# Trunk of mixer, cross-attention and feed-forward sublayers over 1024 tokens

A Trainium2 kernel in Tile, and a series of changes to it. Each change is traced through the code, then its result is given.

The kernel runs six sublayers (`mix0`, `xa0`, `ffn0`, `mix1`, `xa1`, `ffn1`) over 1024 tokens in eight tiles of 128, with activations kept between sublayers in DRAM tiles and in the normalised, transposed `hn` tiles. Most matrix products are done as three matmuls on high and low parts that `split` makes on the scalar, vector or gpsimd engine, while some use plain F32 operands directly. Almost all SBUF tiles share one tag `u` with `UNITS` slots, and most weights arrive through `fetch`, which loads a `raw` tile (three slots) and splits it into a `u` pair. The generator `mem_kv` computes the cross-attention keys and values of both layers in steps that `side` takes in the chunk loop and between the attention steps of `mix0`. Tile places every semaphore and gives slots in the order of first writes, so the slot counts decide whether the kernel can be built.

## The inputs

The reference program's inputs, by name, type and shape:

~~~text
x: float32 [1, 1024, 1024]
mem: float32 [1, 256, 1024]
positions: int32 [1, 1024]
g_mix_pre: float32 [2, 1024]
g_mix_post: float32 [2, 1024]
g_xattn_pre: float32 [2, 1024]
g_xattn_post: float32 [2, 1024]
g_mem: float32 [2, 1024]
g_ffn_pre: float32 [2, 1024]
g_ffn_post: float32 [2, 1024]
ev_w_in: float32 [1, 1024, 1968]
ev_g_q: float32 [1, 256]
ev_w_uq: float32 [1, 256, 768]
ev_g_kv: float32 [1, 128]
ev_w_ukv: float32 [1, 128, 1024]
ev_w_gate: float32 [1, 16, 256]
ev_b_gate: float32 [1, 256]
ev_g_gla: float32 [1, 128]
ev_w_out: float32 [1, 1024, 1024]
od_w_in: float32 [1, 1024, 2048]
od_conv_w: float32 [1, 4, 1024]
od_conv_b: float32 [1, 1024]
od_w_q: float32 [1, 4, 256, 256]
od_w_k: float32 [1, 4, 256, 256]
od_w_v: float32 [1, 4, 256, 256]
od_w_gates: float32 [1, 3072, 8]
od_b_gates: float32 [1, 8]
od_g_hnorm: float32 [1, 1024]
od_skip: float32 [1, 1024]
od_w_out: float32 [1, 1024, 1024]
xa_w_q: float32 [2, 1024, 1024]
xa_w_k: float32 [2, 1024, 1024]
xa_w_v: float32 [2, 1024, 1024]
xa_w_o: float32 [2, 1024, 1024]
ffn_w1: float32 [2, 1024, 4096]
ffn_w2: float32 [2, 4096, 1024]
~~~

## The kernel

This version passes the check below. Parts that the changes do not touch are left out, as marked.

~~~python
import math
from contextlib import ExitStack, contextmanager
import concourse.bass as bass
import concourse.tile as tile
from concourse import mybir
F32 = mybir.dt.float32
F32R = mybir.dt.float32r
I32 = mybir.dt.int32
U8 = mybir.dt.uint8
AF = mybir.ActivationFunctionType
ALU = mybir.AluOpType
AX = mybir.AxisListType
P = 128
D = 1024
S = 1024
NT = S // P
HALF = 512
EPS = 1e-6
NEG = -1.0e30
LEVELS = (64, 32, 16, 8, 4, 2, 1)
STAGES = ("mem", "mix0", "xa0", "ffn0", "mix1", "xa1", "ffn1")
UNITS = 45
RAW = 3
SIDE = (1, 3, 5, 7, 9, 11, 13)
def half_cols(half):
    return slice(half * HALF, half * HALF + HALF)
def tok_cols(i):
    return slice((i % 4) * P, (i % 4) * P + P)
class Stream:
    def __init__(self, k, srcs, ahead, lo_eng="dve"):
        self.k, self.srcs, self.ahead, self.lo_eng = k, list(srcs), ahead, lo_eng
        self.got, self.n = [], 0
    def fill(self, upto):
        while len(self.got) < min(upto, len(self.srcs)):
            self.got.append(self.k.fetch(self.srcs[len(self.got)], self.lo_eng))
    def next(self):
        self.fill(self.n + 1 + self.ahead)
        r = self.got[self.n]
        self.got[self.n] = None
        self.n += 1
        return r
class Trunk:
    def __init__(self, tc, T, out, stages=STAGES):
        self.tc, self.nc, self.T, self.out = tc, tc.nc, T, out
        self.stages = stages
    def u(self, shape, dt=F32, name="u"):
        return self.up.tile(shape, dt, tag="u", name=name)
    def sm(self, shape, dt=F32, name="s", bufs=2):
        return self.sp.tile(shape, dt, tag=name, name=name, bufs=bufs)
    def t2(self):
        return self.sm([P, 512], name="t2", bufs=3)
    def p1(self, name="p1"):
        return self.pp1.tile([P, 512], F32, tag="p1", name=name)
    def p2(self, name="p2"):
        return self.pp2.tile([P, 2, 512], F32, tag="p2", name=name)
    def parts(self, shape, name):
        return self.u(shape, F32R, name + "h"), self.u(shape, F32R, name + "l")
    @contextmanager
    def psum(self, n1, n2):
        PS = bass.MemoryType.PSUM
        with ExitStack() as es:
            if n1:
                self.pp1 = es.enter_context(self.tc.tile_pool(name=f"ps1_{self.npool}", bufs=n1, space=PS, reuse_waits="tile"))
            if n2:
                self.pp2 = es.enter_context(self.tc.tile_pool(name=f"ps2_{self.npool}", bufs=n2, space=PS, reuse_waits="tile"))
            self.npool += 1
            yield
    def const(self, name):
        src = self.T[name]
        t = self.cp.tile(list(src.shape), F32, name="c_" + name)
        self.nc.sync.dma_start(t, src)
        return t
    def dram(self, name, shape):
        return self.dp.tile(shape, F32, tag=name, name=name)
    def split(self, hi, lo, src, hi_eng="act", lo_eng="dve"):
        nc = self.nc
        if hi_eng == "act":
            nc.scalar.activation(hi, src, AF.Copy)
        elif hi_eng == "dve":
            nc.vector.tensor_copy(hi, src)
        else:
            nc.gpsimd.tensor_copy(hi, src)
        e = nc.vector if lo_eng == "dve" else nc.gpsimd
        e.tensor_tensor(lo, src, hi.bitcast(F32), ALU.subtract)
    def acc3(self, out, terms):
        n = len(terms)
        for i, ((lh, ll), (rh, rl)) in enumerate(terms):
            self.nc.tensor.matmul(out, lh, rh, start=i == 0, stop=False)
            self.nc.tensor.matmul(out, lh, rl, start=False, stop=False)
            self.nc.tensor.matmul(out, ll, rh, start=False, stop=i == n - 1)
    def fetch(self, src, lo_eng="dve"):
        raw = self.rp.tile([P, 1024], F32, tag="raw", name="raw")
# ... lines 93 to 105 left out
    def prefetch(self, n):
        if self.after is not None:
            self.W = self.stream_of(self.after)
            self.W.fill(n)
    def take(self, sub):
        W = self.W or self.stream_of(sub)
        self.W = None
        return W
    def rstd(self, dst, src):
        self.nc.gpsimd.tensor_scalar(dst, src, EPS, None, ALU.add)
        self.nc.gpsimd.tensor_tensor(dst, dst, self.mhalf[:dst.shape[0], :dst.shape[-1]], ALU.pow)
    def bcast_row(self, row):
        return row.broadcast_to([P, row.shape[-1]])
    def load_gain(self, row):
        g = self.u([P, D], F32, "gain")
        self.nc.sync.dma_start(g, self.bcast_row(row))
        return g
    def hn_tiles(self, half):
        if self.hn[half] is None:
            self.hn[half] = [self.parts([P, 2, HALF], "hn") for _ in range(4)]
    def hn_rhs(self, k, half):
        h, l = self.hn[half][k // 2]
        return h[:, k % 2, :], l[:, k % 2, :]
    def hn_lhs(self, k, i):
        h, l = self.hn[i // 4][k // 2]
        return h[:, k % 2, tok_cols(i)], l[:, k % 2, tok_cols(i)]
    def transpose_hn(self, hn, i):
        nc = self.nc
        self.hn_tiles(i // 4)
        for g in range(2):
            ps = self.p1("tp")
            for q in range(4):
                k = 4 * g + q
                nc.tensor.transpose(ps[:, q * P:(q + 1) * P], hn[:, k * P:(k + 1) * P], self.ident)
            v = ps.rearrange("p (a c) -> p a c", c=P)
            for q in range(2):
                h, l = self.hn[i // 4][2 * g + q]
                self.split(h[:, :, tok_cols(i)], l[:, :, tok_cols(i)], v[:, 2 * q:2 * q + 2, :])
    def norm_pre(self, h, gpre, hn=None):
        nc = self.nc
        st = self.sm([P, 2], name="st", bufs=6)
        hn = self.u([P, D], F32, "hn") if hn is None else hn
        nc.scalar.activation(hn, h, AF.Square, scale=1.0 / 32, accum_out=st[:, 0:1])
        self.rstd(st[:, 1:2], st[:, 0:1])
        nc.vector.scalar_tensor_tensor(hn, h, st[:, 1:2], gpre, ALU.mult, ALU.mult)
        return hn
    def open_tail(self):
        self.hn = [None, None]
        return [None if g is None else self.load_gain(g) for g in self.g_rows]
    def tail(self, i, y, gpost, gpre):
        nc = self.nc
        st = self.sm([P, 2], name="st", bufs=6)
# ... lines 158 to 169 left out
    def flush(self, keep=0):
        while len(self.late) > keep:
            self.late.pop(0)()
    def side(self, n=1):
        for _ in range(n):
            if self.memory is not None and next(self.memory, None) is None:
                self.memory = None
# ... lines 177 to 190 left out
    def feature_major(self, w, half, name):
        ps = self.p1(name)
        self.acc3(ps, [(tuple(x[:, k * P:(k + 1) * P] for x in w), self.hn_rhs(k, half)) for k in range(8)])
        return ps
    def logsig(self, dst, src, bias, tmp):
# ... lines 196 to 198 left out
        nc.scalar.activation(tmp, tmp, AF.Ln, bias=1.0)
        nc.vector.tensor_scalar(dst, src, bias, 0.0, ALU.add, ALU.min)
        nc.gpsimd.tensor_tensor(dst, dst, tmp, ALU.subtract)
    def silu(self, dst, src, tmp):
        nc = self.nc
        nc.vector.tensor_scalar(tmp, src, -80.0, None, ALU.max)
        nc.scalar.activation(tmp, tmp, AF.Exp, scale=-1.0)
        nc.scalar.activation(tmp, tmp, AF.Ln, bias=1.0)
        nc.scalar.activation(tmp, tmp, AF.Exp, scale=-1.0)
        nc.vector.tensor_tensor(dst, src, tmp, ALU.mult)
    def run(self):
        tc = self.tc
        self.npool, self.W, self.late = 0, None, []
        with tc.tile_pool(name="const", bufs=1) as self.cp, \
             tc.tile_pool(name="small", bufs=2) as self.sp, \
             tc.tile_pool(name="units", bufs=UNITS) as self.up, \
             tc.tile_pool(name="raw", bufs=RAW) as self.rp, \
             tc.tile_pool(name="dram", bufs=1, space=bass.MemoryType.DRAM) as self.dp:
            self.body()
    def body(self):
        nc, T = self.nc, self.T
        st = self.stages
        subs = [s for s in st if s != "mem"]
        hs = [T["x"]] + [self.dram(f"h{j}", [S, D]) for j in range(len(subs) - 1)] + [self.out]
        names = {"mix": ("g_mix_pre", "g_mix_post"), "xa": ("g_xattn_pre", "g_xattn_post"), "ffn": ("g_ffn_pre", "g_ffn_post")}
        def gain(sub, post):
            return T[names[sub[:-1]][post]][int(sub[-1]):int(sub[-1]) + 1, :]
        self.ident = self.const("ident")
        self.mhalf = self.cp.tile([P, 8], F32, name="mhalf")
        nc.gpsimd.memset(self.mhalf, -0.5)
        self.eps = self.cp.tile([P, 1], F32, name="eps")
        nc.gpsimd.memset(self.eps, EPS)
        self.hn = [None, None]
        self.after = subs[0]
        if "mix0" not in st:
            nc.scalar.preload_act_table_set("natural_log_exp_and_others")
        with self.psum(4, 2):
            gpre = []
            def norm_x(i):
                if not gpre:
                    gpre.append(self.load_gain(gain(subs[0], 0)))
                h = self.u([P, D], F32, "h")
                nc.sync.dma_start(h, T["x"][i * P:(i + 1) * P, :])
                self.transpose_hn(self.norm_pre(h, gpre[0]), i)
            for i in range(NT):
                if i < 4:
                    norm_x(i)
                else:
                    self.late.append(lambda i=i: norm_x(i))
            self.prefetch(3)
            self.memory = self.mem_kv() if "mem" in st else None
        for n, sub in enumerate(subs):
            self.after = None if sub == subs[-1] else subs[n + 1]
            self.g_rows = (gain(sub, 1), None if self.after is None else gain(self.after, 0))
            self.src, self.dst = hs[n], hs[n + 1]
            l = int(sub[-1])
            if sub == "mix0":
                self.mix0()
            elif sub == "mix1":
                self.mix1()
            elif sub[:2] == "xa":
                self.xattn(l)
            else:
                self.ffn(l)
    @staticmethod
    def ffn_order():
        order = [("u", 0), ("u", 1)]
        for j in range(2, 32, 2):
            order += [("u", j), ("u", j + 1), ("d", j - 2), ("d", j - 1)]
        return order[:-1] + [("d", 29), ("d", 30), ("d", 31)]
    def ffn(self, l):
        nc = self.nc
        with self.psum(4, 2):
            W = self.take(f"ffn{l}")
# ... lines 273 to 287 left out
            def down(js, tails=None):
                ws = [W.next() for _ in js]
                hs = [hid.pop(j) for j in js]
                for i in range(NT):
                    c = slice(i * P, (i + 1) * P)
                    y = self.out_proj(lambda k: (hs[k][0][:, c], hs[k][1][:, c]), ws)
                    self.flush(2)
                    if not acc or len(acc) <= i:
                        acc.append(self.u([P, D], F32, "acc"))
                        nc.vector.tensor_copy(acc[i], y)
                    else:
                        nc.vector.tensor_tensor(acc[i], acc[i], y, ALU.add)
                    if tails:
                        if i == NT - 1:
                            del ws[:], hs[:]
                        if i == 0:
                            self.prefetch(3)
                        self.tail(i, acc[i], *tails)
                        acc[i] = None
            up([0, 1])
            for j in range(2, 32, 2):
                up([j, j + 1])
                down([j - 2, j - 1] if j < 30 else [28])
            down([29, 30, 31], self.open_tail())
    def mem_kv(self):
        nc, T = self.nc, self.T
        layers = sorted({int(s[-1]) for s in self.stages if s[:2] == "xa"})
        self.kv = {}
        for l in layers:
            kv = self.dram(f"kv{l}", [4, P, 1024])
            g = self.load_gain(T["g_mem"][l:l + 1, :])
            W = Stream(self, [T["xa_w_k"][l, j] for j in range(8)] + [T["xa_w_v"][l, j] for j in range(8)], 2, "pool")
            mt = [self.parts([P, 4, 256], "mt") for _ in range(2)]
            for m in range(2):
                t = self.u([P, D], F32, "mem")
                nc.sync.dma_start(t, T["mem"][m * P:(m + 1) * P, :])
                n = self.norm_pre(t, g)
                del t
                for gq in range(2):
                    ps = self.p1("tp")
                    for q in range(4):
                        k = 4 * gq + q
                        nc.tensor.transpose(ps[:, q * P:(q + 1) * P], n[:, k * P:(k + 1) * P], self.ident)
                    c = slice(m * P, m * P + P)
                    self.split(mt[gq][0][:, :, c], mt[gq][1][:, :, c], ps.rearrange("p (a c) -> p a c", c=P))
            del n
            yield True
            def mem(k, c=slice(None)):
                return tuple(x[:, k % 4, c] for x in mt[k // 4])
            for head in range(4):
                kt = self.u([P, 512], F32, "kt")
                ps = self.p1("kp").rearrange("p (a b) -> p a b", b=256)
                for e in range(2):
                    w = W.next()
                    self.acc3(ps[:, e, :], [(tuple(x[:, k * P:(k + 1) * P] for x in w), mem(k)) for k in range(8)])
                nc.scalar.activation(kt, ps.rearrange("p a b -> p (a b)"), AF.Copy)
                nc.sync.dma_start(kv[head, :, :512], kt)
                yield True
            for head in range(4):
                kt = self.u([P, 512], F32, "kt")
                ps = self.p1("vp").rearrange("p (a b) -> p a b", b=256)
                w = [W.next() for _ in range(2)]
                for m in range(2):
                    self.acc3(ps[:, m, :], [(mem(k, slice(m * P, m * P + P)), tuple(x[:, k % 4 * 256:k % 4 * 256 + 256] for x in w[k // 4])) for k in range(8)])
                del w
                nc.scalar.activation(kt, ps.rearrange("p a b -> p (a b)"), AF.Copy)
                nc.sync.dma_start(kv[head, :, 512:], kt)
                if head == 3:
                    self.kv[l] = kv
                yield True
    def xattn(self, l):
        nc, T = self.nc, self.T
        sc = 1.0 / 16
        W = self.take(f"xa{l}")
        ws, q, oT, pend = [], {}, {}, {}
        def proj(head, half):
            qh, ql = self.parts([P, 2, HALF], "q")
            for e in range(2):
                j = 2 * head + e
                if len(ws) <= j:
                    ws.append(W.next())
                ps = self.feature_major(ws[j], half, "q")
                self.split(qh[:, e, :], ql[:, e, :], ps)
# ... lines 371 to 373 left out
        def scores(head, half):
            qh, ql = q.pop((head, half))
            kv = self.fetch(self.kv[l][head])
            st = self.sm([P, 16], name="stx", bufs=4)
            pt = self.u([P, 4, 256], F32, "prob")
# ... lines 379 to 394 left out
        def values(head, half):
            pt, kv = pend.pop((head, half))
            ph, pl = self.parts([P, 2, HALF], "pt")
            for m in range(2):
                ps = self.p1("pT")
                for i in range(4):
                    nc.tensor.transpose(ps[:, i * P:(i + 1) * P], pt[:, i, m * P:(m + 1) * P], self.ident)
                self.split(ph[:, m, :], pl[:, m, :], ps)
            oh, ol = self.parts([P, 2, HALF], "o")
            for e in range(2):
                ps = self.p1("pv")
                self.acc3(ps, [(tuple(t[:, 512 + m * 256 + e * P:][:, :P] for t in kv), (ph[:, m, :], pl[:, m, :])) for m in range(2)])
                self.split(oh[:, e, :], ol[:, e, :], ps)
            oT[head, half] = (oh, ol)
# ... lines 409 to 439 left out
    def rope_tables(self):
# ... lines 441 to 473 left out
        self.tc.add_manual_dep(pre.ins, last.ins.name, mybir.DependencyInfo(mybir.DependencyClass.NoSync, mybir.DependencyReason.DATA), reason="table set")
    def mix0(self):
# ... lines 476 to 481 left out
        lmask = self.cp.tile([P, len(LEVELS), P], U8, name="lmask")
# ... lines 483 to 486 left out
        ggla = self.cp.tile([P, P], F32, name="ggla")
        nc.sync.dma_start(ggla, self.bcast_row(T["g_gla"]))
        ones = self.cp.tile([P, P], F32, name="ones")
        nc.gpsimd.memset(ones, 1.0)
        W = self.take("mix0")
# ... lines 492 to 494 left out
        def four(x):
            return bass.AP(x.tensor, x.offset, [list(x.ap[0]), [0, 2], [0, 2], [1, P]])
        def heads(x):
            return x.rearrange("p r (a b) -> p r a b", b=P)
        with self.psum(4, 2):
            QK = [self.u([P, 2, 2, 256], F32, "qk") for _ in range(4)]
# ... lines 501 to 535 left out
        def tok(i, ws, ps):
            for k in range(8):
                lh, ll = self.hn_lhs(k, i)
                wh, wl = ws[k // 2]
                c = half_cols(k % 2)
                mm(ps, lh, wh[:, c], start=k == 0, stop=False)
                mm(ps, lh, wl[:, c], start=False, stop=False)
                mm(ps, ll, wh[:, c], start=False, stop=k == 7)
        def sel(t, c, off, aps):
            a = t[:, c % 2, :, :]
            return bass.AP(a.tensor, a.offset + off, [list(a.ap[0])] + aps)
# ... lines 547 to 553 left out
        with self.psum(2, 3):
# ... lines 555 to 558 left out
            def gate(c):
# ... lines 560 to 564 left out
                nc.gpsimd.tensor_tensor(s4, s4, ggla.unsqueeze(1).broadcast_to([P, 4, P]), ALU.mult)
            def intra(c):
                front[c] = self.u([P, 2, 512], F32, "gbuf")
                at = front[c][:, 1, :].rearrange("p (r x) -> p r x", r=2)
                qk, b = QK[c // 2], Bu[c // 2]
                kc, qc = qk[:, c % 2, 0, :], qk[:, c % 2, 1, :]
                nc.vector.tensor_tensor(heads(at), gram(kc, qc), four(self.ident), ALU.mult)
                lev = [self.u([P, 4, 256], F32, "lev") for _ in range(2)]
                for li, h in enumerate(LEVELS):
                    nb = 256 // (2 * h)
                    pat = [[2 * h, nb], [256 + h, 2], [1, h]]
                    e = lev[li // 4][:, li % 4, :]
                    ev = e.rearrange("p (n t h) -> p n t h", t=2, h=h)
                    nc.gpsimd.tensor_tensor(ev, sel(b, c, 0, pat), sel(b, c, h - 1, [[2 * h, nb], [256, 2], [0, h]]), ALU.subtract)
                    nc.scalar.activation(e, e, AF.Exp, scale=1.0 / 16)
                    nc.vector.tensor_tensor(ev, ev, sel(qk, c, 0, pat), ALU.mult)
                    nc.vector.copy_predicated(heads(at), four(lmask[:, li, :]), gram(e, e))
# ... lines 582 to 631 left out
            def latent_in(j):
# ... lines 633 to 637 left out
                nc.sync.dma_start(lat[j], t)
            def latent(src, gain, n):
                part = []
                for j in src:
                    part.append(self.u([P, S], F32, "lat"))
                    nc.sync.dma_start(part[-1], lat[j])
                res = [self.parts([P, S], "lat") for _ in part]
                for half in range(2):
# ... lines 646 to 654 left out
                    for a, x in enumerate(part):
                        nc.vector.scalar_tensor_tensor(x[:, c], x[:, c], gain[:, a:a + 1], rs, ALU.mult, ALU.mult)
                        self.split(res[a][0][:, c], res[a][1][:, c], x[:, c])
                return res
            def rope():
                t = [self.u([P, S], F32, "rope") for _ in range(2)]
                for a in range(2):
                    nc.sync.dma_start(t[a], self.rope[a])
                return t
            def rope_keys():
                pe, kr = self.u([P, S], F32, "pe"), self.u([P, S], F32, "kr")
                nc.sync.dma_start(pe, lat[0])
                cs, sn = rope()
                nc.vector.tensor_tensor(pe[0:32, :], pe[0:32, :], cs[0:32, :], ALU.mult)
                nc.vector.tensor_tensor(pe[32:64, :], pe[32:64, :], sn[32:64, :], ALU.mult)
                nc.scalar.activation(kr[0:32, :], pe[32:64, :], AF.Copy)
                nc.vector.tensor_tensor(kr[64:96, :], pe[0:32, :], kr[0:32, :], ALU.add)
                for b in range(2):
                    self.split(kk[b][0][64:96, :], kk[b][1][64:96, :], kr[64:96, :], lo_eng="pool")
            intra(0)
            gv = [self.u([P, 2, 512], F32, "gv") for _ in range(4)]
            for i in range(NT):
                ps = self.p1("gv")
                tok(i, wv, ps)
                nc.scalar.activation(gv[i // 2][:, i % 2, :], ps, AF.Copy)
            del wv
            wr = [W.next() for _ in range(4)]
            for c in range(NT):
                if c < NT - 1:
                    intra(c + 1)
                gate(c)
                if c < 3:
                    latent_in(c + 1)
                elif c < 5:
                    self.side(2)
                elif c == 5:
                    kn = latent((3,), gkv, 128)[0]
                elif c == 6:
                    qn = latent((1, 2), gq, 256)
                else:
                    kk = [self.parts([96, S], "k") for _ in range(2)]
                    rope_keys()
# ... lines 697 to 699 left out
        with self.psum(4, 2):
# ... lines 701 to 709 left out
            def uq(grp, t, half):
                ps = self.p1("uq")
                self.acc3(ps, [(tuple(w[:, t * 256 + k * P:t * 256 + k * P + P] for w in wuq[grp]), tuple(x[:, half_cols(half)] for x in qn[k])) for k in range(2)])
                return ps
            def group(grp):
# ... lines 715 to 717 left out
                for half in range(2):
# ... lines 719 to 721 left out
                    nc.vector.tensor_tensor(x[:, c], uq(grp, 0, half), cs[:, c], ALU.mult)
                    nc.gpsimd.tensor_tensor(x[:, c], x[:, c], t2, ALU.add)
                qpe[grp] = self.parts([P, S], "qpe")
                self.split(*qpe[grp], x, lo_eng="pool")
                V[grp] = [self.parts([P, 4, 256], "V") for _ in range(2)]
                for i in range(NT):
                    ps = self.p1("V")
                    t = slice(i * P, (i + 1) * P)
# ... lines 730 to 754 left out
            def scores(pair, b, r):
                N = 256 * (r + 1)
# ... lines 757 to 761 left out
                for a in range(2):
# ... lines 763 to 770 left out
                    for n in range(nch):
# ... lines 772 to 776 left out
                        if last:
                            mm(ps[:, n, w - 256:w], unit, cmask[:, a, :], start=False, stop=True)
                    st = self.sm([P, 4], name="sta", bufs=6)
                    nc.vector.tensor_reduce(st[:, 0:1], v, AX.XY, ALU.max, negate=True)
                    nc.gpsimd.tensor_scalar(st[:, 1:2], st[:, 0:1], asc, None, ALU.mult)
                    p = pt[:, 0:N] if r > 1 else pt[:, a, 0:N]
                    nc.scalar.activation(p.rearrange("p (a b) -> p a b", a=nch), v, AF.Exp, bias=st[:, 1:2], scale=asc, accum_out=st[:, 2:3])
                    nc.vector.reciprocal(st[:, 3:4], st[:, 2:3])
                    nc.vector.tensor_scalar(p, p, st[:, 3:4], None, ALU.mult)
                    pts.append(p)
                probs[pair, b, r] = pts
            def turn(pair, b, r):
                pts = probs.pop((pair, b, r))
                probs[pair, b, r] = xs = []
                for jp in range(r + 1):
                    tp = self.p1("pT").rearrange("p (j a q) -> p j a q", j=2, a=2)
                    for jj in range(2):
                        for a in range(2):
                            nc.tensor.transpose(tp[:, jj, a, :], pts[a][:, (2 * jp + jj) * P:(2 * jp + jj + 1) * P], self.ident)
                    x = self.u([P, 2, 2, 256], F32R, "pTs")
                    self.split(x[:, 0], x[:, 1], tp.rearrange("p j a q -> p j (a q)"))
                    xs.append(x)
            def values(pair, b, r):
                xs = probs.pop((pair, b, r))
                vc = slice((2 * pair + b) % 4 * 64, (2 * pair + b) % 4 * 64 + 64)
                for half in range(2):
                    if (pair // 2, half) not in aT:
                        aT[pair // 2, half] = self.parts([P, 2, HALF], "aT")
                po = self.p1("pv")
                for j in range(2 * r + 2):
                    x, jj = xs[j // 2], j % 2
                    vh, vl = (t[:, j % 4, vc] for t in V[pair // 2][j // 4])
                    mm(po[0:64, :256], vh, x[:, 0, jj, :], start=j == 0, stop=False)
                    mm(po[0:64, :256], vh, x[:, 1, jj, :], start=False, stop=False)
                    mm(po[0:64, :256], vl, x[:, 0, jj, :], start=False, stop=j == 2 * r + 1)
                ah, al = aT[pair // 2, r // 2]
                w = slice((r % 2) * 256, (r % 2) * 256 + 256)
                self.split(ah[64 * b:64 * b + 64, pair % 2, w], al[64 * b:64 * b + 64, pair % 2, w], po[0:64, :256])
            seq = [(pair, b, r) for pair in range(4) for b in range(2) for r in range(4)]
            for n, (pair, b, r) in enumerate(seq):
                if n % 16 == 0:
                    group(pair // 2)
                if n % 8 == 0:
                    pair_q(pair)
                    pair_k(pair)
                scores(*seq[n])
                if n % 16 in SIDE:
                    self.side()
                if n > 1:
                    values(*seq[n - 2])
                if n:
                    turn(*seq[n - 1])
            values(*seq[-2])
            turn(*seq[-1])
            values(*seq[-1])
            del kk, kn, qn, wkv, cm, cmr, cmask, unit
            for d in (wuq, qpe, V, qs, probs):
                d.clear()
        with self.psum(4, 2):
            wo = [self.fetch(T["w_out0"][k]) for k in range(8)]
            tails = self.open_tail()
            for i in range(NT):
                c = tok_cols(i)
                g, gh = self.u([P, 4, P], F32, "g"), self.u([P, 2, 4, P], F32R, "gT")
                nc.sync.dma_start(g.rearrange("p a b -> p (a b)"), gd[i])
                self.split(gh[:, 0], gh[:, 1], g)
                def ops(k):
                    if k >= 4:
                        return gh[:, 0, k - 4, :], gh[:, 1, k - 4, :]
                    t = aT[k // 2, i // 4]
                    return t[0][:, k % 2, c], t[1][:, k % 2, c]
                y = self.out_proj(ops, wo)
                self.flush(1)
                if i == NT - 1:
                    del wo[:]
                    aT.clear()
                    self.prefetch(3)
                self.tail(i, y, *tails)
    def mix1(self):
        nc, T = self.nc, self.T
        mm = nc.tensor.matmul
        cw, cb = self.const("conv_w"), self.const("conv_b")
        gh, skip = self.const("g_hnorm"), self.const("skip")
        bgt = self.const("b_gates")
        tmask = self.const("tmask")
        W = self.take("mix1")
        qd, kd, xd, zd = (self.dram(n, [NT, P, 8, P]) for n in ("qd", "kd", "xd", "zd"))
        vd = self.dram("vd", [NT, P, 4, 256])
        def put(dst, half, head, t):
            for e in range(2):
                nc.sync.dma_start(dst[4 * half:4 * half + 4, :, 2 * head + e, :].rearrange("c p t -> p c t"),
                                  t[:, e, :].rearrange("p (c t) -> p c t", t=P))
        with self.psum(6, 1):
# ... lines 870 to 873 left out
            def weights(head):
                wv, wT = self.u([P, 1024], F32, "wvraw"), self.u([P, 2, 512], F32, "wqkT")
                nc.sync.dma_start(wv, T["w_v"][head])
                nc.sync.dma_start(wT.rearrange("p a b -> p (a b)"), T["w_qkT"][head])
                wqk = self.fetch(T["w_qk"][head])
                x = self.u([P, 2, 512], F32R, "wvs")
                wvs = (x[:, 0], x[:, 1])
                self.split(wvs[0], wvs[1], wv[:, :512])
                fold = self.u([36, 2, 256], F32, "fold")
                for a in range(2):
                    ps = self.p1("fold")
                    srcs = [(2, wv[:, 512:])] if a else [(0, wT[:, 0, :]), (1, wT[:, 1, :])]
                    ops = [(m, w, et) for m, w in srcs for et in range(2)]
                    for i, (m, w, et) in enumerate(ops):
                        mm(ps[:36, :256], wg[:, head * 6 + m * 2 + et, :], w[:, et * 256:et * 256 + 256], start=i == 0, stop=i == len(ops) - 1)
                    nc.scalar.activation(fold[:, a, :], ps[:36, :256], AF.Copy)
                ps = self.p1("foldT")
                for a in range(2):
                    for dt in range(2):
                        nc.tensor.transpose(ps[:, (2 * a + dt) * 36:(2 * a + dt) * 36 + 36], fold[:, a, dt * P:(dt + 1) * P], self.ident[:36, :36])
                gf = self.u([P, 2, 4, 36], F32R, "gf")
                self.split(gf[:, 0], gf[:, 1], ps[:, :144].rearrange("p (a b) -> p a b", b=36))
                return wqk, wvs, gf
            def front(head):
                w2 = [W.next() for _ in range(2)]
                xm = [self.u([P, S + 3], F32, "xm") for _ in range(2)]
                for e in range(2):
                    nc.gpsimd.memset(xm[e][:, 0:3], 0.0)
                xs, xcs = {}, {}
                for half in range(2):
                    if half:
                        self.flush()
                    h0 = half * HALF
                    xs[half] = self.parts([P, 2, HALF], "xm")
                    xc = self.u([P, 2, HALF], F32, "xc")
                    for e in range(2):
                        j = 2 * head + e
                        ps = self.feature_major(w2[e], half, "xm")
                        x = xm[e][:, 3 + h0:3 + h0 + HALF]
                        nc.scalar.activation(x, ps, AF.Copy)
                        self.split(xs[half][0][:, e, :], xs[half][1][:, e, :], x, lo_eng="pool")
                        y = xc[:, e, :]
                        nc.vector.tensor_scalar(y, xm[e][:, h0:h0 + HALF], cw[:, j, 0:1], cb[:, j:j + 1], ALU.mult, ALU.add)
                        for tap in range(1, 4):
                            nc.vector.scalar_tensor_tensor(y, xm[e][:, h0 + tap:h0 + tap + HALF], cw[:, j, tap:tap + 1], y, ALU.mult, ALU.add)
                        self.silu(y, y, self.t2())
                    xcs[half] = xc
                heads[head] = (weights(head), xs, xcs)
            def back(head):
                (wqk, wvs, gf), xs, xcs = heads.pop(head)
                for half in range(2):
                    c = half_cols(half)
                    xc = xcs[half]
                    xh, xl = self.parts([P, 2, HALF], "xc")
                    self.split(xh, xl, xc)
                    for e in range(2):
                        j = 2 * head + e
                        nc.gpsimd.tensor_scalar(xc[:, e, :], xc[:, e, :], skip[:, j:j + 1], None, ALU.mult)
                    put(xd, half, head, xc)
                    ps = self.p1("gates")
                    self.acc3(ps[:36, :], [((gf[:, 0, e, :], gf[:, 1, e, :]), (xh[:, e, :], xl[:, e, :])) for e in range(2)]
                              + [((gf[:, 0, 2 + e, :], gf[:, 1, 2 + e, :]), tuple(x[:, e, :] for x in xs[half])) for e in range(2)])
                    if head == 0:
                        nc.scalar.activation(gacc[:, c], ps[:36, :], AF.Copy)
                    else:
                        nc.vector.tensor_tensor(gacc[:, c], ps[:36, :], gacc[:, c], ALU.add)
                    for m, dst in ((0, qd), (1, kd)):
                        t = self.u([P, 2, HALF], F32, "qkt")
                        for e in range(2):
                            ps = self.p1("qk")
                            self.acc3(ps, [(tuple(w[:, m * 512 + k * 256 + e * P:m * 512 + k * 256 + e * P + P] for w in wqk), (xh[:, k, :], xl[:, k, :])) for k in range(2)])
                            nc.scalar.activation(t[:, e, :], ps, AF.Copy, scale=1.0 if m else 1.0 / 16)
                        put(dst, half, head, t)
                    t = self.u([P, 4, 256], F32, "vt")
# ... lines 948 to 960 left out
            R = self.u([P, S], F32, "R")
            nc.gpsimd.memset(R, 0.0)
            reset = self.u([4, S], F32, "reset")
            nc.sync.dma_start(reset, T["reset1"])
            row = [self.u([4, S], F32, f"row{i}") for i in range(5)]
            ig, lf, m, b, tmp = row
            def chunks(t):
                return t.rearrange("p (c t) -> p c t", t=P)
            nc.scalar.activation(tmp, gacc[32:36, :], AF.Abs, bias=bgt[32:36, :])
            nc.scalar.activation(tmp, tmp, AF.Exp, scale=-1.0)
            nc.scalar.activation(tmp, tmp, AF.Ln, bias=1.0)
            nc.vector.tensor_scalar(lf, gacc[32:36, :], bgt[32:36, :], 0.0, ALU.add, ALU.min)
            nc.vector.tensor_scalar(ig, gacc[0:4, :], bgt[0:4, :], None, ALU.add)
            nc.vector.tensor_tensor(lf, lf, tmp, ALU.subtract)
            nc.vector.tensor_tensor_scan(m, lf, ig, 0.0, ALU.add, ALU.max)
            nc.vector.tensor_tensor_scan(b, reset, lf, 0.0, ALU.mult, ALU.add)
            x, y = lf, ig
            nc.vector.tensor_tensor(x, b, m, ALU.subtract)
            nc.vector.tensor_tensor(y, ig, b, ALU.subtract)
            mp, xe = self.sm([4, 8], name="mp", bufs=1), self.sm([4, 8], name="xe", bufs=1)
            nc.gpsimd.memset(mp, 0.0)
            nc.vector.tensor_copy(mp[:, 1:8], chunks(m)[:, 0:7, P - 1])
            nc.vector.tensor_copy(xe, chunks(x)[:, :, P - 1])
            nc.vector.tensor_copy(R[0:4, :], y)
            nc.scalar.activation(R[32:36, :], m, AF.Exp, scale=-1.0)
            nc.vector.tensor_tensor(chunks(tmp), chunks(y), xe.unsqueeze(2).broadcast_to([4, 8, P]), ALU.add)
            nc.scalar.activation(R[64:68, :], tmp, AF.Exp)
            nc.vector.tensor_tensor(chunks(b), chunks(x), mp.unsqueeze(2).broadcast_to([4, 8, P]), ALU.add)
            nc.scalar.activation(b, b, AF.Exp)
            xu = self.dram("xu", [NT, 2, 4, P])
            nc.sync.dma_start(xu[:, 0].rearrange("c h t -> h c t"), chunks(x))
            nc.sync.dma_start(xu[:, 1].rearrange("c h t -> h c t"), chunks(b))
            del row, ig, lf, m, b, tmp, x, y, gacc, reset
            for head in range(4):
                w2 = [W.next() for _ in range(2)]
                for half in range(2):
                    sz = self.u([P, 2, HALF], F32, "sz")
                    for e in range(2):
                        ps = self.feature_major(w2[e], half, "z")
                        self.silu(sz[:, e, :], ps, self.t2())
                    put(zd, half, head, sz)
            del w2, sz
        self.hn = [None, None]
        mT = {}
        with self.psum(8, 0):
            C = [self.u([P, 2, 257], F32, "C") for _ in range(4)]
            ch = {}
            def within(c):
                qc, kc = self.u([P, 8, P], F32, "qc"), self.u([P, 8, P], F32, "kc")
                va = self.u([P, 4, 257], F32, "va")
                bx = self.u([P, 2, 4, P], F32, "bx")
                nc.sync.dma_start(kc.rearrange("p a b -> p (a b)"), kd[c].rearrange("p a b -> p (a b)"))
                nc.sync.dma_start(qc.rearrange("p a b -> p (a b)"), qd[c].rearrange("p a b -> p (a b)"))
                nc.sync.dma_start(bx.rearrange("p a h t -> p (a h t)"), self.bcast_row(xu[c:c + 1].rearrange("c a h t -> c (a h t)")))
                nc.sync.dma_start(va[:, :, 0:256], vd[c])
                nc.gpsimd.memset(va[:, :, 256:257], 1.0)
                ps = self.p1("Rt")
                nc.tensor.transpose(ps[:, 0:P], R[:, c * P:(c + 1) * P], self.ident)
                cl = self.sm([P, 3, 4], name="cl", bufs=3)
                nc.scalar.activation(cl, ps[:, 0:96].rearrange("p (a b) -> p a b", b=32)[:, :, 0:4], AF.Copy)
                ew = self.u([P, 4, P], F32, "ew")
                for h in range(4):
                    nc.vector.scalar_tensor_tensor(ew[:, h, :], bx[:, 0, h, :], cl[:, 0, h:h + 1], tmask, ALU.add, ALU.add)
                nc.scalar.activation(ew, ew, AF.Exp)
                ps = self.p1("S").rearrange("p (a b) -> p a b", b=P)
                for h in range(4):
                    for e in range(2):
                        mm(ps[:, h, :], kc[:, 2 * h + e, :], qc[:, 2 * h + e, :], start=e == 0, stop=e == 1)
                nc.vector.tensor_tensor(ew, ew, ps, ALU.mult)
                if c:
                    q4 = qc.rearrange("p (h e) t -> p h e t", e=2)
                    nc.gpsimd.tensor_tensor(q4, q4, bx[:, 1].unsqueeze(2).broadcast_to([P, 4, 2, P]), ALU.mult)
                kw = None
                if c < NT - 1:
                    kw = self.u([P, 4, 256], F32, "kw")
                    for hh in range(2):
                        ps = self.p1("kT")
                        for a in range(4):
                            nc.tensor.transpose(ps[:, a * P:(a + 1) * P], kc[:, 4 * hh + a, :], self.ident)
                        for a in range(2):
                            h = 2 * hh + a
                            nc.scalar.activation(kw[:, h, :], ps[:, a * 256:a * 256 + 256], AF.Copy, scale=cl[:, 2, h:h + 1])
                ch[c] = (qc, va, bx, cl, ew, kw)
            def across(c):
                qc, va, bx, cl, ew, kw = ch.pop(c)
                xg, zg = self.u([P, 8, P], F32, "xg"), self.u([P, 8, P], F32, "zg")
                for t, src in ((xg, xd), (zg, zd)):
                    nc.sync.dma_start(t.rearrange("p a b -> p (a b)"), src[c].rearrange("p a b -> p (a b)"))
                st = self.sm([P, 4, 8], name="stm1")
                bn = self.sm([P, 4, 6], name="bn")
                hb = self.u([P, D], F32, "hb")
                for h in range(4):
                    ps = self.p1("num")
                    mm(ps[:, 0:257], ew[:, h, :], va[:, h, :], start=True, stop=c == 0)
                    if c:
                        for e in range(2):
                            mm(ps[:, 0:257], qc[:, 2 * h + e, :], C[h][:, e, :], start=False, stop=e == 1)
                    nc.vector.bn_stats(bn[:, h, :], ps[:, 0:256])
                    nc.vector.bn_aggr(st[:, h, 0:2], bn[:, h, :])
                    w = st[:, h, 2:3]
                    s = st[:, h, 3:4]
# ... lines 1062 to 1106 left out
def pack(inputs):
    import numpy as np
    f = {k: np.asarray(v) for k, v in inputs.items()}
    def fm(w):
        K, N = w.shape
        return np.ascontiguousarray(w.reshape(K // P, P, N // P, P).transpose(2, 1, 0, 3).reshape(N // P, P, K))
    def km(w):
        return np.ascontiguousarray(w.reshape(w.shape[0] // P, P, w.shape[1]))
    def cols(v):
        return np.ascontiguousarray(v.reshape(-1, P).T)
    A = {}
# ... lines 1118 to 1130 left out
    def swap(t):
        return np.concatenate([t[..., 16:], t[..., :16]], axis=-1)
# ... lines 1133 to 1152 left out
    A["inv_freq"] = np.tile(inv, 8)[:, None]
    A["rope_sign"] = np.tile(np.repeat(np.float32([-1, 1]), 16), 4)[:, None]
# ... lines 1155 to 1164 left out
    def blk(w):
        return w.reshape(2, P, 256).transpose(1, 0, 2).reshape(P, 512)
# ... lines 1167 to 1181 left out
    A["reset1"] = np.tile(rs[:4], (1, 8))
# ... lines 1183 to 1186 left out
def kernel(**inputs):
# ... lines 1188 to 1190 left out
    A = pack(inputs)
    nc = bacc.Bacc("TRN2", target_bir_lowering=False, num_devices=1)
    arrays = {f"in_{k}_dram": v for k, v in A.items()}
    T = {k: nc.dram_tensor(f"in_{k}_dram", v.shape, mybir.dt.from_np(v.dtype), kind="ExternalInput").ap() for k, v in A.items()}
    out = nc.dram_tensor("out_0_dram", (S, D), F32, kind="ExternalOutput").ap()
# ... lines 1196 to 1200 left out
~~~

## The check

Each version is built for the chip and then run in the instruction-level simulator with its race detector on. The run must end, and the outputs must be finite and agree with the reference within bounds. A version can fail by a data race (a PSUM bank conflict among them), a semaphore race, a deadlock, NaN or inf, wrong values, a read of memory that it has not written, or a refusal by the build. The simulator fills memory that was never written with NaN and refuses most reads of bytes that still belong to an earlier tile. Tile gives a tile its slot at its first write; tiles of one tag take their slots in the order in which the code first writes them, while other ready work may be reordered; a deadlock over slots is found when the kernel is built.

## Change 1, to the kernel above

~~~diff
--- before.py
+++ after.py
@@ -21,7 +21,8 @@
 STAGES = ("mem", "mix0", "xa0", "ffn0", "mix1", "xa1", "ffn1")
 UNITS = 45
 RAW = 3
-SIDE = (1, 3, 5, 7, 9, 11, 13)
+VT = 2
+SIDE = (1, 3, 4, 5, 7, 9, 11, 13)
 def half_cols(half):
     return slice(half * HALF, half * HALF + HALF)
 def tok_cols(i):
@@ -233,13 +234,15 @@
         if "mix0" not in st:
             nc.scalar.preload_act_table_set("natural_log_exp_and_others")
         with self.psum(4, 2):
-            gpre = []
+            gpre = self.load_gain(gain(subs[0], 0))
+            hs0 = [self.u([P, D], F32, "h") for _ in range(NT)]
+            for i in range(4):
+                nc.sync.dma_start(hs0[i], T["x"][i * P:(i + 1) * P, :])
             def norm_x(i):
-                if not gpre:
-                    gpre.append(self.load_gain(gain(subs[0], 0)))
-                h = self.u([P, D], F32, "h")
-                nc.sync.dma_start(h, T["x"][i * P:(i + 1) * P, :])
-                self.transpose_hn(self.norm_pre(h, gpre[0]), i)
+                if i < 4:
+                    nc.sync.dma_start(hs0[i + 4], T["x"][(i + 4) * P:(i + 5) * P, :])
+                self.transpose_hn(self.norm_pre(hs0[i], gpre), i)
+                hs0[i] = None
             for i in range(NT):
                 if i < 4:
                     norm_x(i)
@@ -671,9 +674,10 @@
                 nc.vector.tensor_tensor(kr[64:96, :], pe[0:32, :], kr[0:32, :], ALU.add)
                 for b in range(2):
                     self.split(kk[b][0][64:96, :], kk[b][1][64:96, :], kr[64:96, :], lo_eng="pool")
-            intra(0)
             gv = [self.u([P, 2, 512], F32, "gv") for _ in range(4)]
             for i in range(NT):
+                if i == VT:
+                    intra(0)
                 ps = self.p1("gv")
                 tok(i, wv, ps)
                 nc.scalar.activation(gv[i // 2][:, i % 2, :], ps, AF.Copy)
~~~

The change issues the loads of `x` ahead through a list `hs0`, moves `intra(0)` into the `gv` loop at `i == VT`, and adds a step to `SIDE`. Two things are to be checked: whether the `UNITS` slots cover `hs0[4]` to `hs0[7]` alongside the `mix0` tiles until `norm_x` frees them, and whether `intra(0)` at its new place finds slots for `gbuf` and `lev`.

The loop before `norm_x` and the calls `norm_x(0)` to `norm_x(3)` write all eight `hs0` tiles, and tiles 0 to 3 end with `norm_pre`. What stays is the gain, `hs0[4]` to `hs0[7]` and the eight `hn` tiles of half 0, 13 slots. `prefetch(3)` adds three weight pairs, 19. A late `norm_x` writes one `hn` and, the first time, eight tiles of half 1: at the last call, with seven weight pairs, `c0` and two `QK` tiles, 36 of 45. Its `hs0[i]` is already loaded, and each call frees one.

At `i == VT` 16 `hn` tiles, four `wv` pairs, three `wr` pairs fetched ahead, four `QK` and four `Bu` tiles are held, 38 slots. `gv[0]` is written, and `intra(0)` adds `gbuf` and two `lev`, 42. The other three `gv` tiles make 45. The last reader of a `lev` slice, `gram(e, e)`, needs no `gv` tile, so neither waits on the other.

The new `SIDE` gives 4 + 16 = 20 steps, and `mem_kv` yields 9 times per layer, 18 in all. Both entries of `self.kv` are set inside `mix0`.

Verdict: it passes the check.

Result: the version passed the check.

## Change 2, to the kernel above

~~~diff
--- before.py
+++ after.py
@@ -21,7 +21,8 @@
 STAGES = ("mem", "mix0", "xa0", "ffn0", "mix1", "xa1", "ffn1")
 UNITS = 45
 RAW = 3
-SIDE = (1, 3, 5, 7, 9, 11, 13)
+VT = 3
+SIDE = (1, 3, 4, 5, 7, 9, 11, 13)
 def half_cols(half):
     return slice(half * HALF, half * HALF + HALF)
 def tok_cols(i):
@@ -323,6 +324,7 @@
                 nc.sync.dma_start(t, T["mem"][m * P:(m + 1) * P, :])
                 n = self.norm_pre(t, g)
                 del t
+                yield True
                 for gq in range(2):
                     ps = self.p1("tp")
                     for q in range(4):
~~~

The change adds a `yield True` after each `norm_pre` in `mem_kv`, adds 4 to `SIDE`, and defines a constant `VT`. Two things are to be checked: whether the calls of `side` advance `mem_kv` far enough that `self.kv[l]` is set before `xattn(l)` reads it, and whether the `u` tile `n`, now held across a yield, leaves enough slots for the code that runs between.

Each layer of `mem_kv` now yields 2 + 1 + 4 + 4 = 11 times, 22 in all. `mix0` calls `self.side(2)` at `c` 3 and 4 and one step for each of eight `SIDE` values in both halves of `seq`: 4 + 16 = 20. Step 11 sets `self.kv[0]` in time for `xattn(0)`. Layer 1 gets nine steps and stops after its second V head.

`n` costs one slot, and the transposes after the yield release it. More stays when `mix0` ends: the last two V heads must still read four `mt` tiles and the two weight pairs fetched ahead, 8 of 45 `u` slots.

`xattn(0)` needs 16 `hn` tiles, leaving at most 21. `proj` keeps eight weight pairs in `ws` for both halves and a pair per head in `q`. Three `q` pairs take 6, so at most 15 remain for 16 weight tiles, and a `wl` of head 3 finds none. Its `raw` waits for that subtract, the three `raw` slots fill, and the next `fetch` waits. `q` waits for `scores`, which needs a `fetch`; `hn` and `ws` wait for head 3; `mt` waits for later steps. The circle is closed.

Verdict: it deadlocks.

Result: the version deadlocked.

~~~text
DeadlockException: Deadlock detected!
Tile raw_7075 (needed by I-7076, InstDMACopy from kernel.py::94) is waiting for a slot of tag 'raw' (without tag= or offset=, a tile's tag is its name) of pool 'raw' (bufs=3); all of that tag's slots are held by raw_6840, raw_6875, raw_6971.
[cut]
~~~

## Change 3, to the kernel above

~~~diff
--- before.py
+++ after.py
@@ -323,6 +323,7 @@
                 nc.sync.dma_start(t, T["mem"][m * P:(m + 1) * P, :])
                 n = self.norm_pre(t, g)
                 del t
+                yield True
                 for gq in range(2):
                     ps = self.p1("tp")
                     for q in range(4):
~~~

The change adds a `yield True` in `mem_kv` between `norm_pre` and the transposes of each memory half, with `SIDE` left as printed. Two things are to be checked: whether tile `n` keeps its slot and contents until the transposes after the yield, and whether the steps that `side` takes reach the `head == 3` assignment of `self.kv[l]` for both layers before `xattn` fetches from it.

`norm_pre` writes `n`, and its readers, the `nc.tensor.transpose` calls on `n[:, k * P:(k + 1) * P]`, stand behind the new yield. A slot is released only after all accessors, so `n` keeps slot and contents.

Two layers of 2 + 1 + 4 + 4 yields make 22 steps. `mix0` takes four at `c` 3 and 4 and 14 from seven `SIDE` values over 32 turns, 18. `self.kv[0]` is set on step 11, before `xattn(0)`. Layer 1 gets seven steps and stops after its last K head. The V heads still have to read four `mt` tiles and two weight pairs fetched ahead, so 8 of 45 `u` slots stay taken.

In `xattn(0)` the `hn` tiles take 16, and at most 21 are left. Eight pairs in `ws`, used for both halves, and the `q` pairs of heads 0 to 2 need 16 + 6 = 22. A `wl` of head 3 gets no slot, so its `raw` is not released, all three `raw` slots fill, and the `fetch` that follows waits. `q` ends only in `scores` behind its own `fetch`, `hn` and `ws` only after head 3's projection, `mt` only in later steps. Nothing can move.

Verdict: it deadlocks.

Result: the version deadlocked.

~~~text
DeadlockException: Deadlock detected!
Tile raw_6947 (needed by I-6948, InstDMACopy from kernel.py::93) is waiting for a slot of tag 'raw' (without tag= or offset=, a tile's tag is its name) of pool 'raw' (bufs=3); all of that tag's slots are held by raw_6712, raw_6747, raw_6843.
[cut]
~~~

## Change 4, on top of change 1

~~~diff
--- before.py
+++ after.py
@@ -21,8 +21,7 @@
 STAGES = ("mem", "mix0", "xa0", "ffn0", "mix1", "xa1", "ffn1")
 UNITS = 45
 RAW = 3
-VT = 2
-SIDE = (1, 3, 4, 5, 7, 9, 11, 13)
+SIDE = (1, 3, 5, 7, 9, 11, 13)
 def half_cols(half):
     return slice(half * HALF, half * HALF + HALF)
 def tok_cols(i):
@@ -674,10 +673,9 @@
                 nc.vector.tensor_tensor(kr[64:96, :], pe[0:32, :], kr[0:32, :], ALU.add)
                 for b in range(2):
                     self.split(kk[b][0][64:96, :], kk[b][1][64:96, :], kr[64:96, :], lo_eng="pool")
+            intra(0)
             gv = [self.u([P, 2, 512], F32, "gv") for _ in range(4)]
             for i in range(NT):
-                if i == VT:
-                    intra(0)
                 ps = self.p1("gv")
                 tok(i, wv, ps)
                 nc.scalar.activation(gv[i // 2][:, i % 2, :], ps, AF.Copy)
~~~

The change puts `intra(0)` back before the `gv` loop and restores the seven-entry `SIDE`, while keeping the early loads of `x` into `hs0`. Two things are to be checked: whether `intra(0)` and the `gv` tiles get unit slots in this order of first writes, and whether the slots that `hs0[4]` to `hs0[7]` take early leave enough for `prefetch(3)` and the start of `mix0`.

The order of first writes is `gbuf`, two `lev`, then `gv[0]` to `gv[3]`. Around them 16 `hn` tiles, the four `wv` pairs that `tok` indexes by `k // 2`, three `wr` pairs fetched ahead, four `QK` and four `Bu` tiles are held, 38 slots. `intra(0)` makes 41 and the `gv` tiles 45 of 45, even with both `lev` still in use. `lev` is read by `gram(e, e)` and needs nothing that the `gv` loop writes, so a `gv` tile could only wait for work that is free to finish.

After `norm_x(3)` the gain, `hs0[4]` to `hs0[7]` and eight `hn` tiles of half 0 are held, 13 slots. `prefetch(3)` adds six, 19. The late calls add one working `hn` and eight tiles of half 1, at the last call, with seven weight pairs, `c0` and two `QK` tiles, 36 of 45, while each frees its `hs0[i]` at `norm_pre`.

`mem_kv` yields 1 + 4 + 4 = 9 times per layer. Four steps at `c` 3 and 4 and 14 from `SIDE` make 18, and step 18 runs the `head == 3` assignment before its yield, so `self.kv[1]` is set when `mix0` ends.

Verdict: it passes the check.

Result: the version passed the check.
